# A change to a kernel

A Trainium2 kernel in raw Bass. Each change is traced through the code before it is run; then its result is given, and at the end why.

## The inputs

From the reference program:

~~~python
D_MODEL = 2048
BATCH = 1
SEQ = 256
DEPTH = 1
CHUNK = 64
MIX_WIDTH = D_MODEL
GLA_HEADS = 4
GLA_DV = MIX_WIDTH // 2 // GLA_HEADS
GLA_DK = GLA_DV // 2
GLA_GATE_RANK = 16
GLA_TAU = 16.0
RET_HEADS = 4
RET_DV = MIX_WIDTH // 2 // RET_HEADS
RET_DK = RET_DV
ROPE_BASE = 10000.0
PEER_HEADS = 8
PEER_NKEYS = 128
PEER_N = PEER_NKEYS * PEER_NKEYS
PEER_QDIM = 256
PEER_TOPK = 16
PEER_TOKEN_BLOCK = 128
LN_EPS = 1e-5
DEEPNORM_ALPHA = (2 * DEPTH) ** 0.25
DEEPNORM_BETA = (8 * DEPTH) ** -0.25
PROJ_SIZES = (GLA_HEADS * GLA_DK, GLA_HEADS * GLA_DK, GLA_HEADS * GLA_DV, GLA_HEADS * GLA_DV, GLA_GATE_RANK,
              RET_HEADS * RET_DK, RET_HEADS * RET_DK, RET_HEADS * RET_DV, RET_HEADS * RET_DV)
PROJ_COLS = sum(PROJ_SIZES)
VALUE_SLOTS = (2, 7)
kernel_name = "hybrid_gla_retention_peer_block"
_drawn_inputs = setup_inputs
def setup_inputs(seed: int = 0) -> dict:
    key = jax.random.key(seed)
    ks = jax.random.split(key, 16)
    f32 = jnp.float32
    def nrm(k, shape, scale):
        return jax.random.normal(k, shape, f32) * scale
    col_scale = jnp.concatenate([jnp.full((n,), DEEPNORM_BETA if i in VALUE_SLOTS else 1.0, f32)
                                 for i, n in enumerate(PROJ_SIZES)])
    return {
        "x": nrm(ks[0], (BATCH, SEQ, D_MODEL), 1.0),
        "w_in": nrm(ks[1], (DEPTH, D_MODEL, PROJ_COLS), D_MODEL ** -0.5) * col_scale,
        "w_gla_gate_up": nrm(ks[2], (DEPTH, GLA_GATE_RANK, GLA_HEADS * GLA_DK), GLA_GATE_RANK ** -0.5),
        "b_gla_gate": nrm(ks[3], (DEPTH, GLA_HEADS * GLA_DK), 0.1),
        "gla_norm_g": 1.0 + nrm(ks[4], (DEPTH, GLA_HEADS * GLA_DV), 0.02),
        "ret_norm_g": 1.0 + nrm(ks[5], (DEPTH, RET_HEADS * RET_DV), 0.02),
        "w_out": nrm(ks[6], (DEPTH, MIX_WIDTH, D_MODEL), MIX_WIDTH ** -0.5 * DEEPNORM_BETA),
        "ln1_g": 1.0 + nrm(ks[7], (DEPTH, D_MODEL), 0.02),
        "ln1_b": nrm(ks[8], (DEPTH, D_MODEL), 0.02),
        "w_peer_q": nrm(ks[9], (DEPTH, D_MODEL, PEER_HEADS * PEER_QDIM), D_MODEL ** -0.5),
        "peer_subkeys": nrm(ks[10], (DEPTH, PEER_HEADS, 2, PEER_NKEYS, PEER_QDIM // 2), (PEER_QDIM // 2) ** -0.5),
        "peer_u": nrm(ks[11], (DEPTH, PEER_N, D_MODEL), D_MODEL ** -0.5),
        "peer_v": nrm(ks[12], (DEPTH, PEER_N, D_MODEL), DEEPNORM_BETA),
        "ln2_g": 1.0 + nrm(ks[13], (DEPTH, D_MODEL), 0.02),
        "ln2_b": nrm(ks[14], (DEPTH, D_MODEL), 0.02),
    }
def setup_inputs(seed=0):
    import zlib
    import numpy as np
    out = dict(_drawn_inputs(seed))
    spreads = {}
    factors = {'gla_norm_g': 3.24, 'ret_norm_g': 3.302, 'ln2_g': 2.781, 'ln2_b': 2.788}
    for name, (base, spread) in spreads.items():
        noise = np.random.default_rng([zlib.crc32(name.encode()), seed]).standard_normal(out[name].shape)
        drawn = base * np.exp(spread * noise) if base else spread * noise
        out[name] = jnp.asarray(drawn.astype(out[name].dtype))
    for name, factor in factors.items():
        out[name] = (out[name] * factor).astype(out[name].dtype)
    return out
~~~

## The kernel

This version passes the check below. Parts that the changes do not touch are left out, as marked.

~~~python
import numpy as np
from contextlib import ExitStack
import concourse.bass as bass
from concourse import mybir
F32 = mybir.dt.float32
F32R = mybir.dt.float32r
U32 = mybir.dt.uint32
ALU = mybir.AluOpType
ACT = mybir.ActivationFunctionType
AX = mybir.AxisListType
P = 128
T, D = 256, 2048
TT, KT = T // P, D // P
# ... lines 14 to 16 left out
RH, RDK, RDV = 4, 256, 256
# ... lines 18 to 29 left out
A_END, V_END, B_END, O_END, Q_END = 6, 10, 14, 18, 22
STEPS = 8
VRING = 8
LEAD = 3
# ... lines 34 to 38 left out
def constants():
# ... lines 40 to 51 left out
    scale = np.float32(RDK ** -0.5)
# ... lines 53 to 57 left out
def build(nc, x, w_in, w_up, b_gate, gla_g, ret_g, w_out, ln1_g, ln1_b, w_q, subkeys, peer_u, peer_v,
          ln2_g, ln2_b, keep_c, mix_c, out):
    ctx = ExitStack()
    with ctx:
        sem = lambda name: ctx.enter_context(nc.semaphore(name))
        base = -(-nc.sbuf_base // 64) * 64
        K = 1024
        def at(name, off, shape, dt=F32):
            return nc.alloc_sbuf_tensor_at(name, shape, dt, offset=base + off)
        BIG, HT, WRK, CST = 0, 128 * K, 160 * K, 200 * K
        act_w = at("act_w", BIG, [P, 2, T // 4, P // 2, 4])
        xT = at("xT", HT, [P, 2, KT, T], F32R)
        xT_hi, xT_lo = xT[:, 0], xT[:, 1]
        raw = at("raw", BIG, [P, RING, 2 * COL])
        w_lo = at("w_lo", BIG, [P, RING, 2 * COL], F32R)
        w_hi = at("w_hi", BIG + 32 * K, [P, HI_RING, 2 * COL], F32R)
        proj_v = at("proj_v", BIG + 64 * K, [P, TT, 4 * COL])
        proj_n = at("proj_n", BIG + 96 * K, [P, 24, T])
        mixc = at("mixc", WRK, [P, sum(MIX.values())])
        x_sb = at("x_sb", WRK + 13 * K, [P, TT, D])
        o_sb = at("o_sb", WRK + 13 * K, [P, TT, D])
        gains = at("gains", BIG + 96 * K, [P, D])
        glr_raw = at("glr_raw", BIG + 80 * K, [P, KT, P])
        glr_hi = at("glr_hi", BIG + 64 * K, [P, KT, P], F32R)
        glr_lo = at("glr_lo", BIG + 72 * K, [P, KT, P], F32R)
        wup = at("wup", WRK + 37 * K, [P, GH * GDK])
        small = at("small", CST + 6656, [P, 200])
        keepc = at("keepc", CST + 1536, [P, sum(KEEP.values())])
        b_cum, lvl_e, k_out, a_gla = (at(n, BIG + (48 + 4 * i) * K, [P, 4, T]) for i, n in enumerate(("b_cum", "lvl_e", "k_out", "a_gla")))
        lvl_q, lvl_k = at("lvl_q", BIG + 120 * K, [P, 4, T]), at("lvl_k", BIG + 124 * K, [P, 4, T])
        q_in = at("q_in", WRK + 29 * K, [P, 4, T])
        a_far = at("a_far", WRK + 33 * K, [P, GH, P])
        q_far = at("q_far", WRK + 35 * K, [P, GH, 4, CH])
        a_ret = at("a_ret", BIG + 48 * K, [P, RH, 3, P])
# ... lines 92 to 101 stand in the diff
        scores = at("scores", BIG + 80 * K, [P, TT, 2 * PH, NK])
        cand = at("cand", BIG + 96 * K, [P, TT * PH, TOPK * TOPK])
        vals = at("vals", BIG + 112 * K, [P, TT, 2 * PH, TOPK])
        idx_u = at("idx_u", BIG + 114 * K, [P, TT, 2 * PH, TOPK], U32)
        idx_f = at("idx_f", BIG + 116 * K, [P, TT, PH, 2, TOPK])
        tops = at("tops", BIG + 118 * K, [P, TT * PH, TOPK])
        sel_u = at("sel_u", BIG + 119 * K, [P, TT * PH, TOPK], U32)
        sel_ab = at("sel_ab", BIG + 120 * K, [P, 2, TT * PH, TOPK], U32)
        sel_f = at("sel_f", BIG + 122 * K, [P, 2, TT * PH, TOPK])
        ijg = at("ijg", BIG + 124 * K, [P, 3, TT, P])
        u_raw = [at(f"u_raw{s}", off, [P, 4 * COL]) for s, off in enumerate((WRK, WRK + 8 * K, BIG + 64 * K))]
# ... lines 113 to 115 left out
        hot_j = at("hot_j", CST, [P, 4, P])
        hot_i = at("hot_i", CST + 2560, [P, 4, P])
        pick_ig = at("pick_ig", CST + 4608, [P, 2, T])
        cross_sb = [at("cross_early", CST + 2560, [P, T]), at("cross_late", CST + 6656, [P, T])]
        HALF = D // 2
        v_raw = at("v_raw", WRK, [P, VRING, HALF])
        v_lo = at("v_lo", WRK, [P, VRING, HALF], F32R)
        v_hi = at("v_hi", HT, [P, 4, HALF], F32R)
        m_hi = at("m_hi", CST + 2560, [P, 2, T], F32R)
        m_lo = at("m_lo", CST, [P, 2, T], F32R)
        v_hi4 = at("v_hi4", BIG + 32 * K, [P, 8, HALF], F32R)
        m_hi4, m_lo4 = at("m_hi4", BIG + 8 * K, [P, 4, T], F32R), at("m_lo4", BIG + 12 * K, [P, 4, T], F32R)
# ... lines 128 to 134 stand in the diff
                if k == name:
                    return tensor[:, off:off + n]
                off += n
        ident = cols(keepc, KEEP, "ident")
        iota = cols(keepc, KEEP, "iota")
        mc = lambda name: cols(mixc, MIX, name)
        bias4 = small[:, 0:4]
        stat6 = small[:, 8:8 + 96].rearrange("p (n s) -> p n s", s=6)
        mv = small[:, 104:136].rearrange("p (n s) -> p n s", s=2)
        rstd = small[:, 136:152]
# ... lines 145 to 149 left out
        glrT = at("glrT", CST + 4608, [P, T])
        ps = ctx.enter_context(nc.psum_tensor("ps", [P, 8, 512], F32))
        def bank(i, n=1):
            return ps[:, i:i + n, :].rearrange("p a b -> p (a b)")
        lvl_x = bank(6, 2)
        iota_ps = bank(6)[:, 0:P]
        pick = bank(2, 2).rearrange("p (n a) -> p n a", a=TOPK)
        def tile_w(half, il):
            return act_w[:, half, :, bass.ds(il, 1), :].rearrange("p q o t -> p q (o t)")
        def by_four(row):
            return row.rearrange("p (q t) -> p q t", t=4)
        def u_bank(i):
            return bank((0, 1, 7)[i % 3])
        def slot(j, f):
            return (4 * j + f) % UR
        keep_in, mix_in, glrw_in, wup_in = sem("keep_in"), sem("mix_in"), sem("glrw_in"), sem("wup_in")
        x_in = [sem(f"x_in{i}") for i in range(4)]
        x_half, raw_half, hi_half, lo_half = sem("x_half"), sem("raw_half"), sem("hi_half"), sem("lo_half")
        raw_in = [sem(f"raw_in{i}") for i in range(RING)]
        step_free, hi_done, lo_done, acc_free = sem("step_free"), sem("hi_done"), sem("lo_done"), sem("acc_free")
        tr_done, tr_hi, tr_lo = sem("tr_done"), sem("tr_hi"), sem("tr_lo")
        glrw_hi, glrw_lo, glr_done, glrT_done, logit_done = (sem(n) for n in ("glrw_hi", "glrw_lo", "glr_done", "glrT_done", "logit_done"))
        logsig_act, b_done, decay_act, decay_d, decay_done = (sem(n) for n in ("logsig_act", "b_done", "decay_act", "decay_d", "decay_done"))
        lvl_diff, lvl_exp, lvl_ready, lvl_mm, lvl_acc = (sem(n) for n in ("lvl_diff", "lvl_exp", "lvl_ready", "lvl_mm", "lvl_acc"))
# ... lines 174 to 181 stand in the diff
        ut_done, uhi_done, ulo_done, uparts_free, gelu_done, gelu_free = (
            sem(n) for n in ("ut_done", "uhi_done", "ulo_done", "uparts_free", "gelu_done", "gelu_free"))
        cross_done, u_sum = sem("cross_done"), sem("u_sum")
        iota_done, ones_done, hot_done, spread_mm, spread_free = sem("iota_done"), sem("ones_done"), sem("hot_done"), sem("spread_mm"), sem("spread_free")
        v_in = [sem(f"v_in{i}") for i in range(4)]
        v_hi_done, m_hi_done, v_lo_done, v_free, sum_done = sem("v_hi_done"), sem("m_hi_done"), sem("v_lo_done"), sem("v_free"), sem("sum_done")
        last_in, y_done, out_done = sem("last_in"), sem("y_done"), sem("out_done")
        ln_stat, ln_rstd = sem("ln_stat"), sem("ln_rstd")
        win = w_in[0]
        w_rows = lambda w, k: w[2 * k * P:2 * (k + 1) * P, :].rearrange("(k p) n -> p k n", p=P)
        wq_rows = w_q[0].rearrange("(q f l) n -> q l f n", q=4, f=KT)
        u_rows = peer_u[0].rearrange("(i b l) (q d) -> i q l b d", b=4, l=32, q=4)
        v_rows = peer_v[0].rearrange("(i j) d -> i j d", j=P)
        def raw_count(g):
            return 16 * (g + 1) if not isinstance(g, int) or g < O_END else 16 * O_END + 64 * (g + 1 - O_END)
        def used(g, k=STEPS - 1):
            return RING + STEPS * g + k + 1
# ... lines 199 to 202 left out
        def _(sp):
            def load_step(g, k, w, col):
                sp.wait_ge(step_free, STEPS * g + k + 1)
# ... lines 206 to 222 left out
            with nc.allow_non_contiguous_dma(reason="512 bias values, one channel a partition"):
                sp.dma_start(bias4, b_gate[0].rearrange("(h p) -> p h", p=P)).then_inc(wup_in, 16)
            load(1, win, GQ + COL)
            sp.dma_start(mixc[:], mix_c).then_inc(mix_in, 16)
            with sp.Fori(2, A_END) as g:
                load(g, win, RQ + (g - 2) * COL)
            for g in range(A_END, B_END):
                half, first = divmod(g - A_END, 4)
                load(g, win, (GV if first < 2 else RV) + 2 * COL * half + COL * (first % 2))
# ... lines 232 to 239 stand in the diff
                    sp.dma_start(gains[:, D // 2:], ret_g[0:1, :].to_broadcast([P, D // 2])).then_inc(gains_in, 16)
            with sp.Fori(B_END, O_END) as g:
                load(g, w_out[0], (g - B_END) * COL)
            sp.wait_ge(acc_free, freed(B_END + 1))
            sp.dma_start(sk_raw[:], subkeys[0].rearrange("h s k d -> k (h s) d")).then_inc(sk_in, 16)
            for g in range(O_END, Q_END):
                col = (g - O_END) * COL
                for k in range(STEPS):
                    sp.wait_ge(step_free, STEPS * g + k + 1)
                    for q in range(4):
# ... lines 250 to 259 stand in the diff
                    sp.dma_start(u_raw[s][32 * q:32 * q + 32, :].rearrange("p (b d) -> p b d", b=4),
                                 u_rows[bass.ds(i, 1), q].rearrange("i l b d -> l (i b) d")).then_inc(u_in[s], 16)
            load_u(0, 0)
            load_u(1, 1)
            for i in range(2, 9):
                if i == 8:
# ... lines 266 to 269 left out
            with sp.Fori(3, U_TWO // 3) as ii:
# ... lines 271 to 273 left out
            with sp.Fori(U_TWO // 2, P // 2) as ii:
# ... lines 275 to 277 left out
            sp.sem_inc(v_free, VRING)
            def load_v(i, s):
                sp.dma_start(v_raw[:, 2 * s:2 * s + 2, :].rearrange("p a b -> p (a b)"), v_rows[bass.ds(i, 1)].rearrange("i j d -> j (i d)")).then_inc(v_in[s], 16)
            for s in range(2):
                sp.wait_ge(ut_done, 4 * (P - 1) + 4 * s)
                load_v(s, s)
# ... lines 284 to 293 stand in the diff
            sp.dma_start(ln2b_sb[:], ln2_b[0:1, :].to_broadcast([P, D])).then_inc(last_in, 16)
            for a in range(TT):
                for b in range(4):
                    c = slice(b * COL, (b + 1) * COL)
                    sp.wait_ge(y_done, 4 * a + b + 1)
                    sp.dma_start(out[0, a * P:(a + 1) * P, c], h1_again[:, a, c]).then_inc(out_done, 16)
# ... lines 300 to 305 stand in the diff
            def hi_steps(g, ks):
                for k in ks:
                    act.wait_ge(raw_in[k], raw_count(g))
                    act.wait_ge(step_free, used(g, k - HI_RING))
                    act.activation(w_hi[:, k % HI_RING, :], raw[:, k, :], ACT.Copy).then_inc(hi_done, 1)
            def evac_n(g, dst, tile):
                act.wait_ge(step_free, used(g))
                act.activation(dst[:, tile:tile + 4, :], bank(2 * (g % 2), 2).rearrange("p (a b) -> p a b", a=4), ACT.Copy).then_inc(acc_free, 1)
            def evac_t(g):
                act.wait_ge(step_free, used(g))
                act.activation(proj_v[:, :, (g - A_END) * COL:(g - A_END + 1) * COL], ps[:, 2 * (g % 2):2 * (g % 2) + 2, :], ACT.Copy).then_inc(acc_free, 1)
# ... lines 317 to 321 left out
            def level_exp(l):
                act.wait_ge(lvl_diff, l + 1)
                act.activation(lvl_e[:], lvl_e[:], ACT.Abs)
                act.drain()
                if l == 0:
                    act.wait_ge(lvl_free, 1)
                act.activation(lvl_x, lvl_e[:].rearrange("p h t -> p (h t)"), ACT.Exp, scale=-1.0).then_inc(lvl_exp, 1)
# ... lines 329 to 336 left out
            act.activation(w_hi[:, 0, 0:COL], raw[:, 0, 0:COL], ACT.Copy).then_inc(hi_half, 1)
            act.wait_ge(raw_in[0], 16)
            act.activation(w_hi[:, 0, COL:2 * COL], raw[:, 0, COL:2 * COL], ACT.Copy).then_inc(hi_done, 1)
# ... lines 340 to 345 left out
            act.activation(glr_hi[:], glr_raw[:], ACT.Copy).then_inc(glrw_hi, 1)
# ... lines 347 to 350 left out
            act.activation(glrT[0:RANK, :], bank(4)[0:RANK, 0:T], ACT.Copy).then_inc(glrT_done, 1)
# ... lines 352 to 356 left out
            act.drain()
            hi_steps(1, (7,))
            act.activation(lvl_q[:], lvl_e[:], ACT.Exp, scale=-1.0)
            act.drain()
            act.activation(lvl_k[:], lvl_q[:], ACT.Ln, bias=1.0).then_inc(logsig_act, 1)
# ... lines 362 to 370 left out
            for g in range(4, A_END + 1):
                hi_steps(g, (0,))
                level_exp(2 * g - 8)
                hi_steps(g, (1, 2, 3, 4))
                level_exp(2 * g - 7)
                hi_steps(g, (5, 6, 7))
            for g in range(A_END + 1, B_END):
                hi_steps(g, range(4))
                evac_t(g - 1) if g <= V_END else gate(g - 1)
                hi_steps(g, range(4, STEPS))
            for c in range(3):
                act_turn(act, 1, c)
                hi_steps(B_END, (c,))
            act_turn(act, 1, 3)
            gate(B_END - 1)
            for c in range(4, 8):
                hi_steps(B_END, (c - 1,))
                act_turn(act, 1, c)
            hi_steps(B_END, (7,))
            for g in range(B_END + 1, O_END):
                hi_steps(g, range(STEPS))
            hi_steps(O_END, range(4))
# ... lines 393 to 419 stand in the diff
                hi_steps(g, (0,))
                if g > O_END + 1:
                    evac_scores(g - O_END - 2)
                hi_steps(g, (1, 2, 3))
                evac_n(g - 1, qT, 4 * (g - 1 - O_END))
                hi_steps(g, range(4, STEPS))
            evac_scores(2)
            def u_high(ii, j, fs):
                for f in fs:
                    act.wait_ge(ut_done, ii * 24 + 4 * j + f + 1)
                    act.activation(u_hi[:, slot(j, f), :], u_t[:, slot(j, f), :], ACT.Copy).then_inc(uhi_done, 1)
            def cross(ii, j, late):
                act.wait_ge(uparts_free, ii * 24 + 4 * j + UR + 4)
                act.activation(cross_sb[late][:], u_bank(j)[:, T:2 * T], ACT.Copy).then_inc(cross_done, 1)
            def gelu(ii, j, far):
                act.wait_ge(u_sum, ii * 6 + j + 1)
                z = u_bank(j)[:, 0:T]
# ... lines 437 to 442 left out
            def ones(n):
                act.activation(act_w[:, 1, 4 * n:4 * n + 4].rearrange("p q (a i) t -> p (q a) (i t)", i=P // 4), iota.unsqueeze(1).to_broadcast([P, 8, P]),
                               ACT.Copy, bias=1.0, scale=0.0).then_inc(ones_done, 1)
# ... lines 446 to 453 left out
            act.activation(iota_ps, iota, ACT.Copy).then_inc(iota_done, 1)
# ... lines 455 to 462 left out
            for i in range(U_TURN // 6 * 6, U_SPREAD + 2):
                u_tile(i // 6, i % 6, 1)
                if i == U_TURN + 1:
                    act.wait_ge(ijg_mm, 1)
                    act.activation(pick_ig[:], ps[:, 4:6, 0:T], ACT.Copy).then_inc(ijg_sb, 1)
# ... lines 468 to 477 left out
            def v_first(s):
                act.wait_ge(v_in[s], 16)
                act.wait_ge(uparts_free, UR + 4 * (P - 1) + 2 * s + 1)
                act.activation(v_hi[:, 2 * s, :], v_raw[:, 2 * s, :], ACT.Copy).then_inc(v_hi_done, 1)
                act.wait_ge(spread_free, P - U_SPREAD)
                act.activation(by_four(m_hi[:, s, :]), tile_w(0, s), ACT.Copy).then_inc(m_hi_done, 1)
# ... lines 484 to 487 left out
                act.activation(v_hi[:, 2 * s + 1, :], v_raw[:, 2 * s + 1, :], ACT.Copy).then_inc(v_hi_done, 1)
            def v_high(ii, s, half, last=False):
                vh = [v_hi4[:, 2 * s + h, :] if last else v_hi[:, 2 * (s % 2) + h, :] for h in range(2)]
                act.wait_ge(v_in[s], ii * 16 + 16)
                if not last:
                    act.wait_ge(v_free, ii * 8 + 2 * s + 5)
                act.activation(vh[0], v_raw[:, 2 * s, :], ACT.Copy).then_inc(v_hi_done, 1)
                if not last:
                    act.wait_ge(v_free, ii * 8 + 2 * s + 6)
                act.activation(by_four(m_hi4[:, s, :] if last else m_hi[:, s % 2, :]),
                               tile_w(half, ii * 4 + s - P // 2 * half), ACT.Copy).then_inc(m_hi_done, 1)
                act.activation(vh[1], v_raw[:, 2 * s + 1, :], ACT.Copy).then_inc(v_hi_done, 1)
# ... lines 500 to 502 left out
                v_high(0, s, 0)
            with act.Fori(1, P // 8) as ii:
                for s in range(4):
                    v_high(ii, s, 0)
            act.wait_ge(gelu_free, P - U_SPREAD)
# ... lines 508 to 517 stand in the diff
        def norm_apply(dve, o, gain, shift, a, done):
# ... lines 519 to 524 stand in the diff
            dve.tensor_tensor(xT_lo[:, sl, :].rearrange("p a b -> p (a b)"), bank(4 + c % 4),
                              xT_hi[:, sl, :].rearrange("p a b -> p (a b)").bitcast(F32), ALU.subtract).then_inc(tr_lo, 1)
        @block.vector
        def _(dve):
            dve.memset(power[:], -0.5)
            for c in range(8):
                turn_lo(dve, 0, c)
            dve.wait_ge(glrw_hi, 1)
            dve.tensor_tensor(glr_lo[:], glr_raw[:], glr_hi[:].bitcast(F32), ALU.subtract).then_inc(glrw_lo, 1)
# ... lines 534 to 536 left out
            for h in range(GH):
                dve.tensor_scalar(k_out[:, h, :], bank(5, 2)[:, h * T:(h + 1) * T], bias4[:, h:h + 1], 0.0, ALU.add, ALU.min)
            dve.wait_ge(mix_in, 16)
            dve.drain()
            dve.tensor_tensor(k_out[:], k_out[:], lvl_k[:], ALU.subtract)
            dve.drain()
            for h in range(GH):
                dve.tensor_tensor_scan(b_cum[:, h, :], mc("scan"), k_out[:, h, :], 0.0, ALU.mult, ALU.add)
            dve.drain()
            dve.tensor_scalar(b_cum[:], b_cum[:], 1.0 / 16.0, None, ALU.mult).then_inc(b_done, 1)
            dve.drain()
            chunks = lambda t: t[:].rearrange("p h (c n) -> p (h c) n", n=CH)
            dve.tensor_tensor(chunks(lvl_q), chunks(b_cum)[:, :, CH - 1:CH].to_broadcast([P, GH * NCH, CH]), chunks(b_cum), ALU.subtract).then_inc(decay_d, 1)
# ... lines 550 to 553 left out
            dve.drain()
# ... lines 555 to 557 left out
            dve.drain()
# ... lines 559 to 561 left out
            dve.drain()
            dve.tensor_tensor(q_far[:, :, 2:4, :].rearrange("p h c n -> p h (c n)"), q_far[:, :, 0:2, :].rearrange("p h c n -> p h (c n)"),
                              whole(1).to_broadcast([P, GH, 2 * CH]), ALU.mult).then_inc(decay_done, 1)
            dve.drain()
            masks = mc("masks").rearrange("p (l n) -> p l n", l=LEVELS + 1)
            def gather(n):
# ... lines 568 to 570 left out
                if n == 0:
                    dve.tensor_tensor(a8, s, masks[:, LEVELS:LEVELS + 1, :].to_broadcast([P, 8, P]), ALU.mult).then_inc(lvl_free, 1)
                    dve.drain()
                    dve.tensor_copy(a8[0:CH, :, CH:P], bank(4)[0:CH, :].rearrange("p (a b) -> p a b", a=8))
                    dve.tensor_copy(a_far[:].rearrange("p h n -> p (h n)"), bank(5)).then_inc(far_sb, 1)
                else:
                    dve.drain()
                    dve.copy_predicated(a8, masks[:, n - 1:n, :].bitcast(U32).to_broadcast([P, 8, P]), s).then_inc(lvl_acc, 1)
            cos2, sin2 = (mc(n).unsqueeze(1).to_broadcast([P, 2, T]) for n in ("cos", "sin"))
            def rotate(g):
# ... lines 581 to 586 left out
                dve.drain()
                dve.tensor_tensor(t1, t1, cos2, ALU.mult)
                dve.tensor_tensor(t2, t2, cos2, ALU.mult)
                dve.drain()
                dve.tensor_tensor(dst[:, :, 0, :], t1, rot_tmp[:, :, 0, :], ALU.subtract)
                dve.tensor_tensor(dst[:, :, 1, :], t2, rot_tmp[:, :, 1, :], ALU.add).then_inc(rot_done, 1)
            x4 = lvl_x.rearrange("p (h t) -> p h t", h=GH)
            for l in range(LEVELS):
# ... lines 595 to 599 left out
                dve.tensor_tensor(blocks(lvl_e), bb, bb[:, :, m - 1:m].to_broadcast([P, GH * T // (2 * m), 2 * m]), ALU.subtract).then_inc(lvl_diff, 1)
# ... lines 601 to 605 left out
                dve.tensor_tensor(lvl_k[:], gk, x4, ALU.mult).then_inc(lvl_ready, 1)
# ... lines 607 to 614 left out
            def head_moments(first):
                dve.drain()
# ... lines 617 to 620 left out
                dve.drain()
            dve.wait_ge(gains_in, 32)
            for h in range(GH):
# ... lines 624 to 626 left out
                dve.tensor_tensor(o_sb[:, :, c], both_heads(h), gains[:, c].unsqueeze(1).to_broadcast([P, TT, GDV]), ALU.mult).then_inc(o_norm, 1)
# ... lines 628 to 630 left out
            dve.drain()
            dve.scalar_tensor_tensor(v4, v4, EPS, mva[:, :, 0:4, 1], ALU.add, ALU.add).then_inc(stat_done, 1)
            decay = mc("decay").rearrange("p (h a n) -> p h (a n)", h=RH, a=3)
            for h in (0, 2):
                dve.wait_ge(rs_mm, h // 2 + 1)
                dve.tensor_tensor(a_ret[:, h:h + 2].rearrange("p h a n -> p h (a n)"), bank(4 + h, 2)[:, 0:6 * P].rearrange("p (h n) -> p h n", h=2),
                                  decay[:, h:h + 2, :], ALU.mult).then_inc(ra_done, 1)
            def ret_norm():
# ... lines 639 to 642 left out
                dve.tensor_scalar(pairs(var16)[:, :, 4:8], mva[:, :, 4:8, 1], EPS, None, ALU.add).then_inc(stat_done, 1)
                for h in range(RH):
                    c = slice(K + h * RDV, K + (h + 1) * RDV)
                    for a in range(TT):
                        n = a * 8 + 4 + h
                        ins = dve.scalar_tensor_tensor(o_sb[:, a, c], both_heads(h)[:, a, :], mv[:, n, 0:1], gains[:, c], ALU.subtract, ALU.mult)
                    ins.then_inc(ro_norm, 1)
            def mix_block(n):
# ... lines 651 to 653 left out
                dve.tensor_tensor(z, z, sig[:], ALU.mult)
                dve.wait_ge(rstd_done, 1 + n // 2)
                dve.drain()
                for h in (2 * n, 2 * n + 1):
                    c = slice(h * GDV, (h + 1) * GDV)
                    for a in range(TT):
                        r = rstd[:, a * 8 + h:a * 8 + h + 1]
                        ins = dve.scalar_tensor_tensor(o_sb[:, a, c], o_sb[:, a, c], r, z[:, a, (h % 2) * GDV:(h % 2 + 1) * GDV], ALU.mult, ALU.mult)
                ins.then_inc(acc_free, 1)
            ret_norm()
            for n in range(3):
                mix_block(n)
            for c in range(4):
                turn_lo(dve, 1, c)
            mix_block(3)
# ... lines 669 to 675 stand in the diff
                dve.scalar_tensor_tensor(y_sb[:, :, c], x_again[:, :, c], float(ALPHA),
                                         ps[:, 2 * (g % 2):2 * (g % 2) + 2, :], ALU.mult, ALU.add).then_inc(acc_free, 1)
                dve.drain()
                stat_block(dve, y_sb, g - B_END)
            def y_last(a):
                g, c = O_END - 1, slice(3 * COL, 4 * COL)
                ins = dve.scalar_tensor_tensor(y_sb[:, a, c], x_again[:, a, c], float(ALPHA), ps[:, 2 * (g % 2) + a, :], ALU.mult, ALU.add)
                if a:
                    ins.then_inc(acc_free, 1)
                dve.drain()
                dve.bn_stats(stat6[:, 4 * a + 3, :], y_sb[:, a, c])
                dve.drain()
# ... lines 688 to 723 stand in the diff
                s = j % 3 if three else j % 2
                if f == 0:
                    if three:
                        before = 2 * (ii - 1) + j // 3 + 3 * (s < 2)
                    elif isinstance(ii, int) and ii == 0:
                        before = j // 2
# ... lines 730 to 735 left out
            def route_best(stage, part):
                a, rows = part // 4, range(4 * (part % 4), 4 * (part % 4) + 4)
                sums = range(2 * part, 2 * part + 2)
                dve.drain()
                if stage == 0:
                    dve.wait_ge(score_sb, part % 4 + 1)
# ... lines 742 to 750 left out
                elif stage == 3:
# ... lines 752 to 754 left out
                    dve.drain()
# ... lines 756 to 773 left out
            def route_split():
                dve.drain()
# ... lines 776 to 779 left out
                dve.drain()
                dve.tensor_tensor(tops[:], tops[:], gmax[:].unsqueeze(2).to_broadcast([P, TT * PH, TOPK]), ALU.subtract).then_inc(soft_d, 1)
                dve.tensor_copy(sel_f[:], sel_ab[:])
            def route_pick(s, a, stage, part):
                h0 = 4 * part
                p4 = pick.rearrange("p (h k) a -> p h k a", h=4)
                dve.drain()
# ... lines 787 to 793 left out
                else:
                    dve.tensor_reduce(ijg[:, s, a, h0 * TOPK:(h0 + 4) * TOPK], pick, AX.X, ALU.add).then_inc(ijg_done, 1)
            def route_gates():
                dve.wait_ge(soft_e, 1)
                dve.drain()
                dve.tensor_reduce(gmax[:], tops[:], AX.X, ALU.add)
                dve.drain()
                dve.reciprocal(rstd[:], gmax[:])
                dve.drain()
                dve.tensor_tensor(ijg[:, 2].rearrange("p a (h k) -> p (a h) k", k=TOPK), tops[:],
                                  rstd[:].unsqueeze(2).to_broadcast([P, TT * PH, TOPK]), ALU.mult).then_inc(ijg_done, 1)
# ... lines 805 to 808 left out
            def u_add(ii, j, late=0):
                dve.wait_ge(cross_done, ii * 6 + j + 1)
                z = u_bank(j)[:, 0:T]
                dve.tensor_tensor(z, z, cross_sb[late][:], ALU.add).then_inc(u_sum, 1)
# ... lines 813 to 849 left out
            def spread(q, r):
                dve.drain()
                dve.wait_ge(spread_mm, q + 1)
                g4 = act_w[:, :, bass.ds(q, 1)].rearrange("p h q i t -> p h (q i) t")
                dve.tensor_tensor(g4, g4, bank(2 + r).rearrange("p (t h i) -> p h i t", t=4, h=2), ALU.mult).then_inc(spread_free, 1)
            def weigh(ii, j):
                i = ii * 6 + j
                dve.drain()
                dve.wait_ge(gelu_done, i + 1)
                w = tile_w(1, i - P // 2)
                dve.tensor_tensor(w, w, by_four(u_bank(j)[:, 0:T]), ALU.mult).then_inc(gelu_free, 1)
# ... lines 861 to 889 left out
            def v_low(ii, s, half, last=False):
# ... lines 891 to 893 left out
                dve.tensor_tensor(v_lo[:, 2 * s, :], v_raw[:, 2 * s, :], vh[0].bitcast(F32), ALU.subtract)
                dve.wait_ge(m_hi_done, ii * 4 + s + 1)
                dve.tensor_tensor(by_four(ml), tile_w(half, ii * 4 + s - P // 2 * half), by_four(mh.bitcast(F32)), ALU.subtract).then_inc(v_lo_done, 1)
                dve.wait_ge(v_hi_done, ii * 8 + 2 * s + 2)
                dve.tensor_tensor(v_lo[:, 2 * s + 1, :], v_raw[:, 2 * s + 1, :], vh[1].bitcast(F32), ALU.subtract).then_inc(v_lo_done, 1)
# ... lines 899 to 903 left out
            with dve.Fori(1, P // 8) as ii:
                for s in range(4):
                    v_low(ii, s, 0)
            with dve.Fori(P // 8, P // 4 - 1) as ii:
                for s in range(4):
# ... lines 909 to 915 stand in the diff
            def last_stat(a, b):
                dve.bn_stats(stat6[:, 4 * a + b, :], h1_again[:, a, b * COL:(b + 1) * COL])
            def last_moments(a):
                dve.drain()
                dve.bn_aggr(mv[:, a, :], stat6[:, 4 * a:4 * a + 4, :])
                dve.drain()
                dve.tensor_scalar(var16[:, a:a + 1], mv[:, a:a + 1, 1], EPS, None, ALU.add).then_inc(ln_stat, 1)
            def last_apply(a, b):
                c = slice(b * COL, (b + 1) * COL)
                norm_apply(dve, h1_again[:, a, c], ln2g_sb[:, c], ln2b_sb[:, c], a, y_done)
            def late_bank(b):
                dve.wait_ge(sum_done, 2 + b)
                last_sum(1, b)
                dve.drain()
# ... lines 930 to 934 left out
            dve.drain()
# ... lines 936 to 952 left out
        def _(pool):
            def lo_steps(g, ks):
                for k in ks:
                    pool.wait_ge(hi_done, STEPS * g + k + 1)
                    pool.tensor_tensor(w_lo[:, k, :], raw[:, k, :], w_hi[:, k % HI_RING, :].bitcast(F32), ALU.subtract).then_inc(lo_done, 1)
            def ln_power(n, c):
                pool.wait_ge(ln_stat, n)
                pool.tensor_tensor(rstd[:, c], var16[:, c], power[:, c], ALU.pow).then_inc(ln_rstd, 1)
            def head_power(n):
                pool.wait_ge(stat_done, n + 1)
                half = lambda t: t.rearrange("p (a h) -> p a h", a=TT)[:, :, 4 * n:4 * n + 4]
                pool.tensor_tensor(half(rstd), half(var16), half(power), ALU.pow).then_inc(rstd_done, 1)
            pool.wait_ge(hi_half, 1)
            pool.tensor_tensor(w_lo[:, 0, 0:COL], raw[:, 0, 0:COL], w_hi[:, 0, 0:COL].bitcast(F32), ALU.subtract).then_inc(lo_half, 1)
            pool.wait_ge(hi_done, 1)
            pool.tensor_tensor(w_lo[:, 0, COL:2 * COL], raw[:, 0, COL:2 * COL], w_hi[:, 0, COL:2 * COL].bitcast(F32), ALU.subtract).then_inc(lo_done, 1)
            lo_steps(0, range(1, STEPS))
            with pool.Fori(1, V_END) as g:
                lo_steps(g, range(STEPS))
            lo_steps(V_END, range(2))
            head_power(0)
            lo_steps(V_END, range(2, STEPS))
            lo_steps(V_END + 1, range(STEPS))
            lo_steps(V_END + 2, range(2))
            head_power(1)
# ... lines 978 to 988 stand in the diff
                r = n % UR
                pool.wait_ge(uhi_done, ii * 24 + n + 1)
                pool.tensor_tensor(u_lo[:, r, :], u_t[:, r, :], u_hi[:, r, :].bitcast(F32), ALU.subtract).then_inc(ulo_done, 1)
            with pool.Fori(0, P // 6) as ii:
                for n in range(24):
# ... lines 994 to 999 stand in the diff
        def _(pe):
            by_tile = lambda s, a, k: s[:, a, k * P:(k + 1) * P]
            def turn(src, use, c, ready, n):
                q = use * 8 + c
                pe.wait_ge(ready, n)
                if c >= 4:
                    pe.wait_ge(tr_lo, q - 3)
                for k in range(2):
                    for a in range(TT):
                        o = (k * TT + a) * P
                        ins = pe.transpose(bank(4 + c % 4)[:, o:o + P], by_tile(src, a, 2 * c + k), ident)
                ins.then_inc(tr_done, 1)
# ... lines 1012 to 1020 left out
            def steps_n(g, ks=range(STEPS)):
                for k in ks:
# ... lines 1023 to 1026 left out
                    else:
                        pe.wait_ge(lo_done, STEPS * g + k + 1)
# ... lines 1029 to 1037 left out
            def steps_t(g, ks=range(STEPS)):
                for k in ks:
                    if k == 0:
                        acc_wait(g)
                    pe.wait_ge(lo_done, STEPS * g + k + 1)
# ... lines 1043 to 1049 left out
            def turned_group(g, steps, src, use, ready, lead=LEAD):
                for c in range(lead):
                    turn(src, use, c, *ready(c))
                for k in range(STEPS):
                    pe.wait_ge(tr_lo, 8 * use + k + 1)
                    steps(g, (k,))
                    if k + lead < 8:
                        turn(src, use, k + lead, *ready(k + lead))
# ... lines 1058 to 1158 left out
            for g in range(B_END + 1, O_END - 1):
                steps_t(g)
            g = O_END - 1
            steps_t(g, range(STEPS - 2))
            pe.wait_ge(lo_done, STEPS * g + STEPS)
            for a in range(TT):
                for k in (STEPS - 2, STEPS - 1):
                    for kt in (2 * k, 2 * k + 1):
                        c, t = slice(kt % 2 * COL, (kt % 2 + 1) * COL), slice(a * P, (a + 1) * P)
                        ins = three(ps[:, 2 * (g % 2) + a, :], xT_hi[:, kt, t], xT_lo[:, kt, t], w_hi[:, k % HI_RING, c], w_lo[:, k, c], False, kt == KT - 1)
                    if a:
                        ins.then_inc(step_free, 1)
                if a == 0:
                    ins.then_inc(y_half, 1)
            pe.wait_ge(sk_in, 16)
            for c in range(4):
                if c == 1:
                    pe.wait_ge(ln_stat, TT)
                for k in range(4):
# ... lines 1178 to 1184 stand in the diff
                    pe.wait_ge(score_sb, n - 1)
                for a in range(TT):
                    for k in range(4):
                        r = 4 * n + k
                        ins = pe.matmul(bank(4 + 2 * (n % 2) + a)[:, k * NK:(k + 1) * NK], qT[:, r, a * P:(a + 1) * P], skT[:, r, :], start=True, stop=True)
                ins.then_inc(score_mm, 1)
            pe.sem_inc(uparts_free, UR)
            for g in range(O_END + 1, Q_END):
                steps_n(g, range(4))
                if g == O_END + 1:
                    pe.wait_ge(tr_lo, 24)
                query_scores(g - O_END - 1)
                steps_n(g, range(4, STEPS))
            def spread(q, r, first):
# ... lines 1199 to 1201 left out
                for k in range(4):
                    ins = pe.matmul(bank(2 + r)[:, k * P:(k + 1) * P], hot_j[:, k, :], hot_i[:, k, :], start=True, stop=True)
                ins.then_inc(spread_mm, 1)
            def u_tile(ii, j, begun=True, spreads=False, first=False, weighed=True):
# ... lines 1206 to 1211 left out
                for f in range(4):
# ... lines 1213 to 1216 left out
                    for k in range(4):
                        c = slice(k * P, (k + 1) * P)
                        kt = 4 * f + k
# ... lines 1220 to 1257 left out
            def v_begin():
                pe.wait_ge(gelu_free, P - U_SPREAD - 2)
                for a in (1, 0):
                    if a == 0:
                        pe.wait_ge(gelu_free, P - U_SPREAD)
                    for h in range(2):
# ... lines 1264 to 1266 left out
                        if a == 0:
                            ins.then_inc(v_free, 1)
            def v_tile(i, s):
                for h in range(2):
# ... lines 1271 to 1273 left out
                    ins.then_inc(v_free, 1)
# ... lines 1275 to 1306 left out
~~~

## The check

Each version is built for the chip and then run in the instruction-level simulator with its race detector on. The run must end, and the outputs must be finite and agree with the reference within bounds. A version can fail by a data race, a semaphore race, a deadlock, NaN or inf, wrong values, a read of memory that it has not written, or a refusal by the build. The simulator fills memory that was never written with NaN and refuses most reads of bytes that still belong to an earlier tile.

## Change 1, to the kernel above

~~~diff
--- before.py
+++ after.py
@@ -92,10 +92,11 @@
         rot_tmp = at("rot_tmp", BIG + 80 * K, [P, 2, 2, T])
         sig = at("sig", BIG + 56 * K, [P, TT, COL])
         y_sb = o_sb
-        ln_g = at("ln_g", BIG + 64 * K, [P, D])
-        ln_b = at("ln_b", BIG + 72 * K, [P, D])
+        ln_rows = at("ln_rows", CST + 5632, [P, 2, KT])
+        n_again = at("n_again", BIG + 32 * K, [P, TT, D])
+        ln1g_sb, ln1b_sb = at("ln1g_sb", BIG + 48 * K, [P, D]), at("ln1b_sb", BIG + 56 * K, [P, D])
         x_again = at("x_again", BIG + 112 * K, [P, TT, D])
-        h1_perm = at("h1_perm", BIG + 80 * K, [P, TT, D])
+        n_perm = at("n_perm", BIG + 80 * K, [P, TT, D])
         qT = at("qT", BIG + 64 * K, [P, 2 * PH, T])
         sk_raw = at("sk_raw", BIG + 96 * K, [P, 2 * PH, P])
         skT = at("skT", BIG + 104 * K, [P, 2 * PH, P])
@@ -128,7 +129,7 @@
         h1_again = at("h1_again", HT + 16 * K, [P, TT, D])
         ln2g_sb = at("ln2g_sb", WRK + 32 * K, [P, D])
         ln2b_sb = at("ln2b_sb", BIG, [P, D])
-        h1_dram = nc.dram_tensor("h1_dram", [T, D], F32, kind="Internal").ap()
+        n_dram = nc.dram_tensor("n_dram", [T, D], F32, kind="Internal").ap()
         def cols(tensor, table, name):
             off = 0
             for k, n in table.items():
@@ -174,8 +175,8 @@
         far_sb, lvl_free, o_mm, o_norm = sem("far_sb"), sem("lvl_free"), sem("o_mm"), sem("o_norm")
         rot_done, rs_mm, ra_done, ro_mm, ro_norm = (sem(n) for n in ("rot_done", "rs_mm", "ra_done", "ro_mm", "ro_norm"))
         sig_done, stat_done, rstd_done, gains_in = (sem(n) for n in ("sig_done", "stat_done", "rstd_done", "gains_in"))
-        x2_in, ln1_in, y_half, h1_done, h1_back, h1_out = (sem(n) for n in ("x2_in", "ln1_in", "y_half", "h1_done", "h1_back", "h1_out"))
-        h1p_done = sem("h1p_done")
+        x2_in, ln1_in, y_half, n_out, n_in, h1_ready = (sem(n) for n in ("x2_in", "ln1_in", "y_half", "n_out", "n_in", "h1_ready"))
+        n_block = sem("n_block")
         sk_in, sk_mm, sk_sb, score_mm, score_sb = (sem(n) for n in ("sk_in", "sk_mm", "sk_sb", "score_mm", "score_sb"))
         soft_d, soft_e, ijg_done, ijg_mm, ijg_sb = (sem(n) for n in ("soft_d", "soft_e", "ijg_done", "ijg_mm", "ijg_sb"))
         u_in = [sem(f"u_in{s}") for s in range(3)]
@@ -232,8 +233,10 @@
                 if g == V_END + 1:
                     sp.wait_ge(ro_mm, RH)
                     sp.dma_start(x_again[:], x[0].rearrange("(a p) d -> p a d", p=P)).then_inc(x2_in, 16)
-                    sp.dma_start(ln_g[:], ln1_g[0:1, :].to_broadcast([P, D])).then_inc(ln1_in, 16)
-                    sp.dma_start(ln_b[:], ln1_b[0:1, :].to_broadcast([P, D])).then_inc(ln1_in, 16)
+                    with nc.allow_non_contiguous_dma(reason="2 x 2048 values, one channel a partition"):
+                        for n, w in enumerate((ln1_g, ln1_b)):
+                            for q in range(4):
+                                sp.dma_start(ln_rows[32 * q:32 * q + 32, n, :], w[0].rearrange("(q f l) -> q l f", q=4, f=KT)[q]).then_inc(ln1_in, 16)
                 if g == A_END + 2:
                     sp.wait_ge(lvl_acc, LEVELS)
                     sp.dma_start(gains[:, 0:D // 2], gla_g[0:1, :].to_broadcast([P, D // 2])).then_inc(gains_in, 16)
@@ -250,10 +253,9 @@
                         sp.dma_start(raw[32 * q:32 * q + 32, k, :].rearrange("p (k n) -> p k n", k=2),
                                      wq_rows[q][:, 2 * k:2 * k + 2, col:col + COL]).then_inc(raw_in[k], 16)
                 if g == O_END + 1:
-                    sp.wait_ge(h1_done, 6)
-                    sp.wait_ge(h1_back, 2)
-                    sp.dma_start(h1_dram.rearrange("(a p) d -> p a d", p=P), y_sb[:]).then_inc(h1_out, 16)
-            sp.wait_ge(h1_out, 16)
+                    sp.wait_ge(n_block, 10)
+                    sp.dma_start(n_dram.rearrange("(a p) d -> p a d", p=P), n_perm[:]).then_inc(n_out, 16)
+            sp.wait_ge(n_out, 16)
             sp.wait_ge(tr_lo, 24)
             def load_u(i, s):
                 for q in range(4):
@@ -284,10 +286,16 @@
             sp.wait_ge(uparts_free, UR + 4 * P)
             for s in range(2, 4):
                 load_v(s, s)
-            sp.dma_start(h1_again[:], h1_dram.rearrange("(a p) d -> p a d", p=P)).then_inc(last_in, 16)
             sp.wait_ge(spread_mm, P - U_SPREAD)
             sp.dma_start(ln2g_sb[:], ln2_g[0:1, :].to_broadcast([P, D])).then_inc(last_in, 16)
-            with sp.Fori(1, P // 4) as ii:
+            with sp.Fori(1, P // 8 + 1) as ii:
+                for s in range(4):
+                    sp.wait_ge(v_free, ii * 8 + 2 * s + 2)
+                    load_v(ii * 4 + s, s)
+            sp.dma_start(n_again[:], n_dram.rearrange("(a p) d -> p a d", p=P)).then_inc(n_in, 16)
+            sp.dma_start(ln1g_sb[:], ln1_g[0:1, :].to_broadcast([P, D])).then_inc(n_in, 16)
+            sp.dma_start(ln1b_sb[:], ln1_b[0:1, :].to_broadcast([P, D])).then_inc(n_in, 16)
+            with sp.Fori(P // 8 + 1, P // 4) as ii:
                 for s in range(4):
                     sp.wait_ge(v_free, ii * 8 + 2 * s + 2)
                     load_v(ii * 4 + s, s)
@@ -300,6 +308,13 @@
             sp.wait_ge(out_done, 16 * TT * 4)
         def act_turn(act, use, c):
             act.wait_ge(tr_done, use * 8 + c + 1)
+            act.activation(xT_hi[:, 2 * c:2 * c + 2, :].rearrange("p a b -> p (a b)"), bank(4 + c % 4), ACT.Copy).then_inc(tr_hi, 1)
+        def act_scaled_turn(act, c):
+            act.wait_ge(tr_done, 16 + c + 1)
+            for k in range(2):
+                z, kt = bank(4 + c % 4)[:, k * T:(k + 1) * T], 2 * c + k
+                act.activation(z, z, ACT.Identity, bias=ln_rows[:, 1, kt:kt + 1], scale=ln_rows[:, 0, kt:kt + 1])
+            act.drain()
             act.activation(xT_hi[:, 2 * c:2 * c + 2, :].rearrange("p a b -> p (a b)"), bank(4 + c % 4), ACT.Copy).then_inc(tr_hi, 1)
         @block.scalar
         def _(act):
@@ -393,27 +408,15 @@
             for c in range(4):
                 act.wait_ge(sk_mm, c + 1)
                 act.activation(skT[:, 4 * c:4 * c + 4, :].rearrange("p a b -> p (a b)"), bank(4 + c), ACT.Copy).then_inc(sk_sb, 1)
-            part = lambda y, b: y.rearrange("p (q f l) -> p q f l", f=KT, q=4)[:, :, 4 * b:4 * b + 4, :]
-            part_perm = lambda h, b: h.rearrange("p (f q l) -> p q f l", f=KT, q=4)[:, :, 4 * b:4 * b + 4, :]
-            def h1_order(b):
-                for a in range(TT):
-                    act.wait_ge(h1_done, 2 * b + a - 1)
-                    act.activation(part_perm(h1_perm[:, a, :], b), part(y_sb[:, a, :], b), ACT.Copy).then_inc(h1p_done, 1)
-            act_turn(act, 2, 0)
-            act_turn(act, 2, 1)
-            h1_order(1)
-            act_turn(act, 2, 2)
-            h1_order(2)
-            hi_steps(O_END, (4,))
-            act_turn(act, 2, 3)
-            h1_order(3)
-            for k in range(5, STEPS):
-                act_turn(act, 2, k - 1)
+            act.wait_ge(ln1_in, 128)
+            for c in range(4):
+                act_scaled_turn(act, c)
+            for k in range(4, STEPS):
                 hi_steps(O_END, (k,))
-            act_turn(act, 2, 7)
-            for a in range(TT):
-                act.activation(part(y_sb[:, a, :], 0), part_perm(h1_perm[:, a, :], 0), ACT.Copy).then_inc(h1_back, 1)
+                act_scaled_turn(act, k)
             def evac_scores(n):
+                if n == 0:
+                    act.wait_ge(n_out, 16)
                 act.wait_ge(score_mm, n + 1)
                 act.activation(scores[:, :, 4 * n:4 * n + 4, :].rearrange("p a r k -> p a (r k)"), ps[:, 4 + 2 * (n % 2):6 + 2 * (n % 2), :], ACT.Copy).then_inc(score_sb, 1)
             for g in range(O_END + 1, Q_END):
@@ -508,10 +511,9 @@
             with act.Fori(P // 8, P // 4 - 1) as ii:
                 for s in range(4):
                     v_high(ii, s, 1)
+            act.wait_ge(h1_ready, 8)
             for s in range(4):
                 v_high(P // 4 - 1, s, 1, last=True)
-        def cols_of(y, b):
-            return y.rearrange("p (q b m) -> p q b m", q=4, b=4)[:, :, b, :]
         def stat_block(dve, y, c):
             for a in range(TT):
                 dve.bn_stats(stat6[:, 4 * a + c, :], y[:, a, c * COL:(c + 1) * COL])
@@ -519,6 +521,8 @@
             dve.scalar_tensor_tensor(o, o, mv[:, a, 0:1], gain, ALU.subtract, ALU.mult)
             dve.drain()
             dve.scalar_tensor_tensor(o, o, rstd[:, a:a + 1], shift, ALU.mult, ALU.add).then_inc(done, 1)
+        def part(row, f0, n):
+            return row.rearrange("p (q f l) -> p q f l", q=4, f=KT)[:, :, f0:f0 + n, :]
         def turn_lo(dve, use, c):
             dve.wait_ge(tr_hi, use * 8 + c + 1)
             sl = slice(2 * c, 2 * c + 2)
@@ -669,7 +673,6 @@
             for c in range(4, 8):
                 turn_lo(dve, 1, c)
             dve.wait_ge(x2_in, 16)
-            dve.wait_ge(ln1_in, 32)
             for g in range(B_END, O_END - 1):
                 c = slice((g - B_END) * COL, (g - B_END + 1) * COL)
                 dve.wait_ge(step_free, used(g))
@@ -688,36 +691,28 @@
                 dve.bn_aggr(mv[:, a, :], stat6[:, 4 * a:4 * a + 4, :])
                 dve.drain()
                 dve.tensor_scalar(var16[:, a:a + 1], mv[:, a:a + 1, 1], EPS, None, ALU.add).then_inc(ln_stat, 1)
-            two = lambda row, c: row.rearrange("p (q f l) -> p q f l", q=4, f=KT)[:, :, 2 * c:2 * c + 2, :]
-            def ln1_first(c, a):
-                o = two(y_sb[:, a, :], c)
-                dve.scalar_tensor_tensor(o, o, mv[:, a, 0:1], two(ln_g[:], c), ALU.subtract, ALU.mult)
+            in_perm = lambda row, f0, n: row.rearrange("p (f q l) -> p q f l", f=KT, q=4)[:, :, f0:f0 + n, :]
+            def ln1_block(f0, n, a):
                 dve.wait_ge(ln_rstd, 1 + a)
-                dve.drain()
-                for kt in (2 * c, 2 * c + 1):
-                    band = lambda row: row.rearrange("p (q f l) -> p q f l", q=4, f=KT)[:, :, kt, :]
-                    ins = dve.scalar_tensor_tensor(h1_perm[:, a, kt * P:(kt + 1) * P].rearrange("p (q l) -> p q l", q=4), band(y_sb[:, a, :]),
-                                                   rstd[:, a:a + 1], band(ln_b[:]), ALU.mult, ALU.add)
-                ins.then_inc(h1p_done, 1)
-            def ln1_block(b, a):
-                norm_apply(dve, cols_of(y_sb[:, a, :], b), cols_of(ln_g[:], b), cols_of(ln_b[:], b), a, h1_done)
+                dve.tensor_scalar(in_perm(n_perm[:, a, :], f0, n), part(y_sb[:, a, :], f0, n), mv[:, a, 0:1], rstd[:, a:a + 1],
+                                  ALU.subtract, ALU.mult).then_inc(n_block, 1)
             dve.wait_ge(y_half, 1)
             y_last(0)
             dve.wait_ge(step_free, used(O_END - 1))
             y_last(1)
             for c in range(2):
                 for a in range(TT):
-                    ln1_first(c, a)
+                    ln1_block(2 * c, 2, a)
+            for a in range(TT):
+                ln1_block(4, 4, a)
             turn_lo(dve, 2, 0)
-            ln1_block(1, 0)
             turn_lo(dve, 2, 1)
-            ln1_block(1, 1)
-            ln1_block(2, 0)
+            for a in range(TT):
+                ln1_block(8, 4, a)
             turn_lo(dve, 2, 2)
-            ln1_block(2, 1)
             turn_lo(dve, 2, 3)
             for a in range(TT):
-                ln1_block(3, a)
+                ln1_block(12, 4, a)
             for c in range(4, 8):
                 turn_lo(dve, 2, c)
             def u_quarter(ii, j, f, three=False):
@@ -909,7 +904,8 @@
                     v_low(ii, s, 1)
             for s in range(4):
                 v_low(P // 4 - 1, s, 1, last=True)
-            dve.wait_ge(last_in, 48)
+            dve.wait_ge(h1_ready, 8)
+            dve.wait_ge(last_in, 32)
             def last_sum(a, b):
                 c = slice(b * COL, (b + 1) * COL)
                 dve.scalar_tensor_tensor(h1_again[:, a, c], h1_again[:, a, c], float(ALPHA), bank(4 * a + b), ALU.mult, ALU.add)
@@ -978,11 +974,10 @@
             lo_steps(V_END + 2, range(2, STEPS))
             with pool.Fori(B_END - 1, O_END) as g:
                 lo_steps(g, range(STEPS))
-            lo_steps(O_END, range(3))
+            lo_steps(O_END, range(2))
             for a in range(TT):
                 ln_power(1 + a, slice(a, a + 1))
-            pool.wait_ge(h1p_done, 4)
-            lo_steps(O_END, range(3, STEPS))
+            lo_steps(O_END, range(2, STEPS))
             with pool.Fori(O_END + 1, Q_END) as g:
                 lo_steps(g, range(STEPS))
             def u_low(ii, n):
@@ -994,6 +989,14 @@
                     u_low(ii, n)
             for n in range(8):
                 u_low(P // 6, n)
+            pool.wait_ge(n_in, 48)
+            for a in range(TT):
+                for b in range(4):
+                    o, n_in_order = part(h1_again[:, a, :], 4 * b, 4), n_again[:, a, :].rearrange("p (f q l) -> p q f l", f=KT, q=4)[:, :, 4 * b:4 * b + 4, :]
+                    pool.wait_ge(v_free, VRING + 2 * (P // 2 + 6 + 4 * a + b))
+                    pool.tensor_tensor(o, n_in_order, part(ln1g_sb[:], 4 * b, 4), ALU.mult)
+                    pool.drain()
+                    pool.tensor_tensor(o, o, part(ln1b_sb[:], 4 * b, 4), ALU.add).then_inc(h1_ready, 1)
             for a in range(TT):
                 ln_power(1 + TT + a, slice(a, a + 1))
         @block.tensor
@@ -1178,7 +1181,7 @@
                     ins = pe.transpose(bank(4 + c)[:, k * P:(k + 1) * P], sk_raw[:, 4 * c + k, :], ident)
                 ins.then_inc(sk_mm, 1)
             pe.wait_ge(sk_sb, 4)
-            turned_group(O_END, steps_n, h1_perm, 2, lambda c: (h1p_done, 2 * c + 2 if c < 2 else 2 * (c // 2) + 4), lead=2)
+            turned_group(O_END, steps_n, n_perm, 2, lambda c: (n_block, 2 * c + 2 if c < 2 else 2 * (c // 2) + 4), lead=4)
             def query_scores(n):
                 pe.wait_ge(acc_free, freed(O_END + n + 2))
                 if n >= 2:
~~~

### Trace

1. Diff, in order.
 - Buffers: `ln_g`, `ln_b` (BIG+64K, 72K) go. `ln_rows` comes at CST+5632, `n_again` at BIG+32K, `ln1g_sb`/`ln1b_sb` at BIG+48K/56K. `h1_perm` becomes `n_perm`, same place; `h1_dram` becomes `n_dram`.
 - Semaphores: seven replaced by seven (`n_out`, `n_in`, `h1_ready`, `n_block` new).
 - SP: eight small loads into `ln_rows`; `n_perm` is stored instead of `y_sb`; the `h1_again` load goes; the v loop is split with three loads between.
 - ACT: `act_scaled_turn`; `evac_scores(0)` waits `n_out`; the last v round waits `h1_ready`.
 - DVE: `ln1_block` writes `n_perm`; the order of turns changes; `last_in` 48 becomes 32; a wait on `h1_ready` is added.
 - Pool: `lo_steps(O_END, ...)` splits at 2; eight blocks build `h1_again`.
 - PE: `turned_group` on `n_perm` with lead=4.

2. `ln_rows` space. It is 2*16*4 = 128 bytes, CST+5632 to 5760. `glrT` at CST+4608 is 1024 bytes and ends at 5632. `pick_ig` covers 4608 to 6656, and `small` starts at 6656. Does `pick_ig` spoil the rows? ACT writes `pick_ig` after `ijg_mm`, later on the same queue than all eight scaled turns. Lines 145-149 are left out, but anything that must outlive `pick_ig` cannot lie in its bytes. No printed buffer collides.

3. `ln_rows` content. Source `"(q f l) -> q l f"`[q] is [32,16]; partition 32q+l, column f gets w[512q+32f+l]. In `n_perm` the view `"p (f q l) -> p q f l"` puts the same element at 128f+32q+l, so transposed tile kt=f has it on partition 32q+l. The operands `ln_rows[:, 0, kt:kt+1]` as scale and `[:, 1, ...]` as bias match. Eight loads give `ln1_in` 128, which is what ACT waits for, and full multiples of 16 per load mean landed data.

4. `act_scaled_turn`. PE fills offset (k*TT+a)*P, so k picks T columns: `bank(...)[:, k*T:(k+1)*T]` agrees with kt = 2c+k. The ACTIVATE reads and writes fp32 in PSUM in place, legal for ScalarE, and the Trainium skill gives func(scale*in+bias) with [P,1] pointers. The read after it on the same engine has `act.drain()` in front. DVE's `turn_lo` waits for `tr_hi`, which the later Copy increments. Does PE rewrite the bank too soon? For c=4, q=20 and it waits `tr_lo` 17, that is `turn_lo(2,0)`; bank 4 is free by then. Turns 0 to 3 take banks 4 to 7, which `pe.wait_ge(sk_sb, 4)` frees. No bank conflict.

5. `n_block` counts. c=0 gives 1,2; c=1 gives 3,4; block (4,4) gives 5,6; (8,4) 7,8; (12,4) 9,10. PE asks 2, 4, 6, 6, 8, 8, 10, 10 for c=0..7, needing kt 2c and 2c+1: c=3 needs kt 6,7, in at 6; c=5 needs 10,11, in at 8; c=7 needs 14,15, in at 10. Both a are covered each time. SP's `n_block` 10 is the whole.

6. Could lead=4 close a cycle? PE turns 0..3 need `n_block` 6, all issued before DVE's first `turn_lo`. ACT then does turns 0..3, DVE lowers 0, 1, emits 7,8, lowers 2,3, emits 9,10. PE step 0 needs `tr_lo` 17 and its weights (hi steps 0-3 are earlier on ACT). PE turn 4 needs `n_block` 8, which hangs only on turns 0 and 1. ACT's `hi_steps(O_END, (4,))` waits for PE step 0, taking HI_RING as 4 from `w_hi` ending where `b_cum` starts at BIG+48K; then turn 4 follows. At k=7 ACT waits for step 3, which needs `tr_lo` 20, from turn 3. Step 7 needs `tr_lo` 24 after turn 7. Pool does two steps, then `ln_power` on `ln_stat`, whose producer needs only group O_END-1. The order runs through.

7. DVE operands. `tensor_scalar` reads `y_sb` with three free dims, with two fp32 pointer scalars. `mv` is written by `bn_aggr` followed by a drain, and `rstd` is covered by `wait_ge(ln_rstd, 1 + a)`. DVE's removed `ln1_in` wait has no remaining reader there; `y_sb` stays untouched after `y_last`.

8. `n_perm` reuse. `scores` holds BIG+80K to 96K, exactly the bytes of `n_perm`. The first writer is `evac_scores(0)` at g = O_END+2: it waits `n_out` 16, so the store has read, and the PE transposes preceded `tr_done` 24, which ACT awaited. The store is issued by SP in g = O_END+1, after that group's loads and before the loads for O_END+2 that ACT also needs, and its own wait is `n_block` 10. `u_raw` 1 (WRK+8K to 16K) covers part of `y_sb` (13K up); SP's `n_out` wait implies every `ln1_block` read has finished.

9. The SP loads in the v loop. First loop ii=1..16, second 17..31: tiles 4..127 once each. At ii=16, s=3 the wait is 16*8+8 = 136, which is 8 + 2*64, so PE has finished tiles 0..63. Half 0 of `act_w` is BIG 0 to 64K and tile 63 is its last; PE's use followed `v_lo_done`, hence DVE's and ACT's reads. The three destinations, 32K to 64K, are free. `n_dram` was written before `n_out`, which SP awaited.

10. Pool blocks. `n_in` 48 is the sum of three loads, waited in full. The first `v_free` wait is 8+2*70 = 148, the last (a=1, b=3) 8+2*77 = 162; the total reached is 256, and those tiles do not hang on `h1_ready`, since ACT waits only before tile 124. Is the increment from SP a confusion? SP adds 8 before `load_v`, on which all PE increments depend, so the count is determined. `h1_again` at HT+16K to 32K was `xT_lo`; by tile 69 PE has passed all u work. `v_hi` ends at HT+16K. Indices: `part` picks d=512q+32f+l for f in 4b..4b+3, and `n_again` is viewed at 128f+32q+l; these agree. Both operands are SBUF, and `pool.drain()` separates the two dependent operations.

11. Last round. `v_hi4` (BIG+32K to 64K) overwrites `n_again` and the gains. ACT waits `h1_ready` 8, eight blocks with one increment each, attached to the second operation, after the last read. DVE's `last_sum` waits the same, and `last_in` has exactly two loads left, so 32 is right.

12. Names. `part` is now an outer function used inside the DVE and Pool bodies; `route_best` and `route_pick` take a parameter of that name, which is local to them. Whether a left-out DVE line rebinds it cannot be seen.

13. Forecast: every new wait has a matching count, and each reused region is guarded. The riskiest new access is the load of `n_again` and the gains into half 0 of `act_w`, closed by the `v_free` wait of 136, with the later overwrite by `v_hi4` closed by `act.wait_ge(h1_ready, 8)`. The version should pass.

Verdict before the run: it passes the check (chance of passing: 88 in 100).

### Result

The version passed the check. It also gave the right result on a Trainium2 chip.

## Why change 1 passed

A near version failed with a data race:

~~~text
RaceCondition: Single-core race (core 0)
WRITE(v_hi4_113) without proper synchronization with prior op READ(n_again_79) which is Pool instruction #699, but this WRITE is only synchronized with Pool instructions through #698.
Prior Instruction I-5659 :  PL TensorTensor wait:S[v_free]>=148 out=[dt.float32@h1_again_116_set:[[4096, 128], [512, 4], [1, 128]]] in=[dt.float32@n_again_79_set:[[4096, 128], [32, 4], [128, 4], [1, 32]], dt.float32@ln1g_sb_80_set:[[2048, 128], [512, 4], [1, 128]]] op=AluOpType.mult 
[cut]
~~~

From that version to this one:

~~~diff
--- before.py
+++ after.py
@@ -512,4 +512,5 @@
                 for s in range(4):
                     v_high(ii, s, 1)
+            act.wait_ge(h1_ready, 8)
             for s in range(4):
                 v_high(P // 4 - 1, s, 1, last=True)
~~~

The riskiest reuse is the last round of ACT. `v_hi4` ([P, 8, HALF], BIG+32K to 64K) covers `n_again` (32K to 48K), `ln1g_sb` (48K to 56K) and `ln1b_sb` (56K to 64K), all read by Pool. With `last=True`, `v_high` skips both `v_free` waits. That leaves `v_in[s]`, reaching 512 at ii=31, whose load for tile 124 waits `v_free` 250. Those counts order ACT behind PE and SP, not behind Pool's eight blocks, which wait on the same `v_free` (148 to 162) independently.

`act.wait_ge(h1_ready, 8)` closes it: each of the eight Pool blocks increments `h1_ready` on its second `tensor_tensor`, after the drain, so 8 follows every read of the three buffers.

The near version lacks only that line. Its message names a write of `v_hi4_113` against a Pool read of `n_again_79` waiting `v_free` >= 148, which is block a=0, b=0 (8 + 2*70). The writer's instruction is cut; the printed writer is ACT. DVE's own `dve.wait_ge(h1_ready, 8)` holds back DVE, not ACT.

The rule comes from the code and the message: a write over bytes another engine reads needs a wait from which that engine's completion follows. Whether the near version would go wrong on a chip is not run.

The trace in hindsight. The forecast was right. Step 11 decided it: `v_hi4` overwrites `n_again` and the gains, and ACT's `h1_ready` 8 orders that; the near version's race confirms that this line carries it.

False step: step 1, "seven replaced by seven". The diff drops four (`h1_done`, `h1_back`, `h1_out`, `h1p_done`) and adds four (`n_out`, `n_in`, `h1_ready`, `n_block`); `x2_in`, `ln1_in` and `y_half` remain. Nothing later uses the figure.

Resting on left-out lines: step 2 on buffers not printed, step 6 on HI_RING being 4, inferred from `w_hi` ending at `b_cum`, step 10 on PE finishing its u work before the v tiles, step 12 on no rebinding of `part`. The passing run shows that none of these caused a fault in this build.

To carry over. When a change places temporary buffers in bytes that a later phase overwrites, check that the overwriting engine waits on the completion of the engine that reads them, directly or through a later increment of an engine that waited for it: a wait held by a third engine alone, or a counter both merely watch, does not order the two.
